# A change to a kernel

A Trainium2 kernel in Tile for eight cores. Each change is traced through the code before it is run; then its result is given, and at the end why.

## The inputs

From the reference program:

~~~python
D_MODEL = 1024
BATCH = 1
SEQ = 1024
DEPTH = 1
ATT_HEADS = 4
ATT_HEAD_DIM = 128
ATT_WIDTH = ATT_HEADS * ATT_HEAD_DIM
IDX_HEADS = 8
IDX_DIM = 64
TOPK_MAX = 256
Q_BLOCK = 128
GLA_HEADS = 4
GLA_DK = 64
GLA_DV = 128
GLA_WIDTH = GLA_HEADS * GLA_DV
GLA_GATE_RANK = 16
GLA_TAU = 16.0
GLA_CHUNK = 64
D_MIX = ATT_WIDTH + GLA_WIDTH
D_FF = ((8 * D_MODEL + 2) // 3 + 255) // 256 * 256
N_MOD = 6
NORM_EPS = 1e-6
IN_SPLITS = (ATT_WIDTH, ATT_WIDTH, ATT_WIDTH,
             IDX_HEADS * IDX_DIM, IDX_DIM, IDX_HEADS,
             GLA_HEADS * GLA_DK, GLA_HEADS * GLA_DK,
             GLA_WIDTH, GLA_WIDTH, GLA_GATE_RANK)
D_IN = sum(IN_SPLITS)
kernel_name = 'hymba_dsa_gla_adaln_block'
_drawn_inputs = setup_float32
def setup_float32(seed: int = 0) -> dict:
    key = jax.random.key(0)
    ks = jax.random.split(key, 16)
    def nrm(k, shape, scale):
        return jax.random.normal(k, shape, jnp.float32) * scale
    return {
        'x': nrm(ks[0], (BATCH, SEQ, D_MODEL), 1.0),
        'c': nrm(ks[1], (BATCH, D_MODEL), 1.0),
        'w_mod': nrm(ks[2], (DEPTH, D_MODEL, N_MOD * D_MODEL), D_MODEL ** -0.5),
        'b_mod': nrm(ks[3], (DEPTH, N_MOD * D_MODEL), 0.02),
        'norm1_g': 1.0 + nrm(ks[4], (DEPTH, D_MODEL), 0.02),
        'w_in': nrm(ks[5], (DEPTH, D_MODEL, D_IN), D_MODEL ** -0.5),
        'w_gate2': nrm(ks[6], (DEPTH, GLA_GATE_RANK, GLA_HEADS * GLA_DK), GLA_GATE_RANK ** -0.5),
        'b_gate2': nrm(ks[7], (DEPTH, GLA_HEADS * GLA_DK), 0.02),
        'att_out_g': 1.0 + nrm(ks[8], (DEPTH, ATT_WIDTH), 0.02),
        'gla_out_g': 1.0 + nrm(ks[9], (DEPTH, GLA_DV), 0.02),
        'w_out': nrm(ks[10], (DEPTH, D_MIX, D_MODEL), D_MIX ** -0.5),
        'norm2_g': 1.0 + nrm(ks[11], (DEPTH, D_MODEL), 0.02),
        'w_gate_up': nrm(ks[12], (DEPTH, D_MODEL, 2 * D_FF), D_MODEL ** -0.5),
        'w_down': nrm(ks[13], (DEPTH, D_FF, D_MODEL), D_FF ** -0.5),
        'final_g': 1.0 + nrm(ks[14], (D_MODEL,), 0.02),
    }
def setup_float32(seed=0):
    import zlib
    import numpy as np
    out = dict(_drawn_inputs(seed))
    spreads = {}
    factors = {'b_gate2': 8.0, 'att_out_g': 7.739, 'gla_out_g': 7.802, 'norm2_g': 4.763, 'final_g': 2.906}
    for name, (base, spread) in spreads.items():
        noise = np.random.default_rng([zlib.crc32(name.encode()), seed]).standard_normal(out[name].shape)
        drawn = base * np.exp(spread * noise) if base else spread * noise
        out[name] = jnp.asarray(drawn.astype(out[name].dtype))
    for name, factor in factors.items():
        out[name] = (out[name] * factor).astype(out[name].dtype)
    return out
def setup_inputs():
    return {k: jnp.asarray(v).astype(jnp.bfloat16) for k, v in setup_float32(0).items()}
~~~

## The kernel

This version passes the check below. Parts that the changes do not touch are left out, as marked.

~~~python
import numpy as np
import concourse.bass as bass
from concourse import mybir
from concourse.libnrt import PhysicalAddress, logical_to_physical_core_id
from concourse.replica_groups import get_dma_mask_from_physical
BF = mybir.dt.bfloat16
F32 = mybir.dt.float32
F32R = mybir.dt.float32r
AF = mybir.ActivationFunctionType
OP = mybir.AluOpType
ET = mybir.EngineType
G = [list(range(8))]
EPS = 1e-6
NROUND = 5
NW = 11
def input_shard_spec():
    return {"x": (None, ("core_a", "core_b", "hbm"), None)}
def _core_table():
    t = np.zeros((8, 128, 24), np.float64)
    pos = np.arange(1024).reshape(8, 128)
    n = pos + 1.0
    p = 256.0 / np.maximum(n, 257.0)
# ... lines 23 to 29 left out
    for r in range(8):
        for j in range(8):
            t[r, :, 8 + j] = 1.0 if j < r else 0.0
            t[r, :, 16 + j] = 1.0 if j == r else 0.0
    return t.reshape(1024, 24).astype(np.float32)
def _const_table():
    i = np.arange(128)
    same = (i[:, None] // 64) == (i[None, :] // 64)
    tri = ((i[:, None] <= i[None, :]) & same).astype(np.float32)
    mid = (i // 64) * 64 + 31
    dmat = tri - ((i[:, None] <= mid[None, :]) & same).astype(np.float32)
    low = (i[None, :] <= i[:, None]).astype(np.float32)
    sel = np.zeros((128, 8), np.float32)
    sel[0:32, 0] = 1.0
# ... lines 44 to 55 left out
def kernel(tc, ins, outs):
    nc = tc.nc
    out = outs[0]
    V, S, T, P, SY = nc.vector, nc.scalar, nc.tensor, nc.gpsimd, nc.sync
    ct_np = _const_table()
    CW = ct_np.shape[1]
# ... lines 62 to 64 left out
    with tc.sbuf_pool(name="sb", bufs=1) as sb, tc.psum_pool(name="ps", bufs=1) as ps:
        order = tc.manual_schedule(engines={ET.PE, ET.DVE, ET.Activation, ET.SP})
        order.__enter__()
        def big():
            return ps.tile([128, 1024], F32, name="big", tag="big", bufs=2)
        def sm(shape=(128, 512), dt=F32):
            return ps.tile(list(shape), dt, name="sm", tag="sm", bufs=2)
        def bank(which):
            return ps.tile([128, 512], F32, name="a" + which, tag="a" + which)
        def jk():
            return sb.tile([128, 1024], BF, name="junk", tag="junk", bufs=2)
        def wait_for(dma, gate):
            tc.add_manual_dep(dma.ins, gate.ins.name, mybir.DependencyInfo(mybir.DependencyClass.Sync, mybir.DependencyReason.DATA), reason="queue order")
        def allgather(dst, src, stream, gate=False):
            with tc.collective(replica_groups=G, shared_outs=[dst], sems=1, stream=stream) as cc:
                (recv,) = cc.sems
                inc = cc.remote_dma_broadcast_einops(dst, src, remote_sem=recv, repeat="R p f -> S p R f")
                if gate:
                    gt_ = sb.tile([1, 1], F32, name="gate", tag="gate", bufs=2)
                    g = tc.keep_in_program_order(P.memset(gt_[:], 0.0))
                cc.wait_inc(recv, inc, acquire=[dst])
            return g if gate else None
        def rsq2(o, parts):
            rsq2_b(o, parts[-1], rsq2_a(parts[:-1]))
        def rsq2_a(parts):
            b = epsc
            for p_ in parts:
                b2 = sb.tile([128, 1], F32, name="b2", tag="b2", bufs=2)
                V.scalar_tensor_tensor(b2[:], p_, 1.0 / 1024, b[:], op0=OP.mult, op1=OP.add)
                b = b2
            return b
        def rsq2_b(o, part, b):
            rsq(o, part, 1.0 / 1024, b[:])
        def rsq(o, v, scale=1.0, bias=None):
            l = sb.tile([128, o.shape[-1]], F32, name="ln", tag=f"ln{o.shape[-1]}", bufs=2)
            S.activation(l[:], v, AF.Ln, scale=scale, bias=0.0 if bias is None else bias)
            S.activation(o, l[:], AF.Exp, scale=-0.5)
        epsc = sb.tile([128, 1], F32, name="epsc")
        P.memset(epsc[:], EPS)
        c80 = sb.tile([128, 1], F32, name="c80")
        P.memset(c80[:], 80.0)
        pid = nc.sync.partition_id()
        x = sb.tile([128, 1024], BF, name="x", tag="x")
        S.dma_start(out=x[:], in_=ins["x"][0])
        identf = sb.tile([128, 128], F32, name="identf")
        S.dma_start(out=identf[:], in_=itab[:, :])
        NV = 77
        cv = sb.tile([8, 128], BF, name="cv")
        S.dma_start(out=cv[:], in_=ins["c"][0].rearrange("(b p) -> b p", p=128))
        vecs = sb.tile([NV, 128], BF, name="vecs")
        P.memset(vecs[0:8, :], 0.0)
        S.dma_start(out=vecs[8:56, :], in_=ins["b_mod"][0].rearrange("(b p) -> b p", p=128))
        S.dma_start(out=vecs[56:64, :], in_=ins["norm1_g"][0].rearrange("(b p) -> b p", p=128))
        S.preload_act_table_set("natural_log_exp_and_others")
        wm1 = sb.tile([128, 8, 256], BF, name="wm1", tag="w", bufs=NW)
        wmod = ins["w_mod"][0].rearrange("(k p) n -> p k n", p=128)
        for k in range(0, 8, 4):
            SY.dma_start(out=wm1[:, k:k + 4, :], in_=wmod[:, k:k + 4, bass.ds(pid * 256, 256)])
        win = ins["w_in"][0].rearrange("(k p) n -> p k n", p=128)
        wi = sb.tile([128, 8, 584], BF, name="wi", tag="kTa")
        for k in (4, 6, 2):
            SY.dma_start(out=wi[:, k:k + 2, :], in_=win[:, k:k + 2, 1536:2120])
        cst = sb.tile([128, CW], F32, name="cst")
        pt = sb.tile([128, 24], F32, name="pt")
        wlr = sb.tile([128, 8, 16], BF, name="wlr")
        SY.dma_start(out=wlr[:], in_=win[:, :, 3656:3672])
        SY.dma_start(out=pt[:], in_=ptab[bass.ds(pid * 128, 128), :])
        wg2 = sb.tile([16, 256], BF, name="wg2")
        bg2 = sb.tile([1, 256], BF, name="bg2")
        queue = []
        def wdma(out_, in_, gate=None):
            d = SY.dma_start(out=out_, in_=in_)
            if gate is not None:
                wait_for(d, gate)
            elif len(queue) >= 4:
                wait_for(d, queue[-4])
            queue.append(d)
        def wload(src, k, n, ks, gate=None):
            t = sb.tile([128, 4096], BF, name="wc", tag="w", bufs=NW)[:, 0:k * n].rearrange("p (k n) -> p k n", k=k)
            for a in range(0, k, ks):
                wdma(t[:, a:a + ks, :], src[:, a:a + ks, :], gate if a == 0 else None)
            return t
        wz = sb.tile([128, 512], BF, name="wz", tag="sl", bufs=2)
        V.memset(wz[:], 0.0)
        identb = sb.tile([128, 128], BF, name="identb")
        V.tensor_copy(identb[:], identf[:])
        onesb = sb.tile([128, 128], BF, name="onesb")
        P.memset(onesb[:], 1.0)
        qiz = sb.tile([128, 8, 128], F32R, name="qiz", tag="fA")
        P.memset(qiz[:].bitcast(F32), 0.0)
        qz = sb.tile([128, 2, 4, 128], BF, name="qz")
# ... lines 156 to 161 left out
        def warm(n):
            p = big()
            for _ in range(n):
                T.matmul(p[:, 0:512], lhsT=wz[:, 0:128], rhs=wz[:], start=True, stop=True)
        warm(2)
        c_p = sm((128, 8), BF)
        T.transpose(c_p[:], cv[:], identb[0:8, 0:8])
        warm(4)
        cf = sb.tile([128, 8], F32, name="cf")
        V.tensor_copy(cf[:], c_p[:])
        ss1 = sb.tile([128, 1], F32, name="ss1")
        V.tensor_tensor_reduce(jk()[:], x[:], x[:], 1.0, 0.0, op0=OP.mult, op1=OP.add, accum_out=ss1[:])
        ec = sb.tile([128, 8], F32, name="ec")
# ... lines 175 to 178 left out
        scf = sb.tile([128, 8], F32, name="scf")
        V.tensor_tensor(scf[:], cf[:], ec[:], op=OP.mult)
        chl = sb.tile([128, 8, 2], BF, name="chl")
        V.tensor_copy(chl[:, :, 0], scf[:])
        V.tensor_tensor(chl[:, :, 1], scf[:], chl[:, :, 0], op=OP.subtract)
        r1 = sb.tile([128, 1], F32, name="r1")
        rsq(r1[:], ss1[:], 1.0 / 1024, epsc[:])
        def mod_gemv(wt, nb, name, gate=False):
            return mod_gather(mod_mm(wt, nb, gate), nb, name, gate)
        def mod_mm(wt, nb, gate=False):
            p = ps.tile([128, nb, 2], F32, name="mp", tag="aA") if gate else sm((128, nb, 2))
            for b in range(nb):
                for k in range(8):
                    T.matmul(p[:, b, :], lhsT=wt[:, k, b * 128:(b + 1) * 128], rhs=chl[:, k, :], start=(k == 0), stop=(k == 7))
            return p
        def mod_gather(p, nb, name, gate=False):
            o = sb.tile([128, nb], F32, name=name)
            V.tensor_reduce(o[:], p[:], axis=mybir.AxisListType.X, op=OP.add)
            every = sb.tile([128, 8, nb], F32, name=name + "e")
            g = allgather(every[:], o[:], name, gate)
            return every, g
        m1_p = mod_mm(wm1, 2, True)
        drf = sb.tile([128, 128], F32, name="drf")
        V.tensor_scalar(drf[:], identf[:], r1[:], None, op0=OP.mult)
        drh = sb.tile([128, 2, 128], BF, name="drh")
        drh_i = V.tensor_copy(drh[:, 0, :], drf[:])
        m1, gate1 = mod_gather(m1_p, 2, "m1", True)
        V.tensor_tensor(drh[:, 1, :], drf[:], drh[:, 0, :], op=OP.subtract)
        vt_p = ps.tile([128, 64], BF, name="vtp", tag="aB")
        T.transpose(vt_p[:], vecs[0:64, :], identb[0:64, 0:64])
        xt_p = [sm(), sm()]
        for k in range(8):
            for u in range(2):
                T.matmul(xt_p[k // 4][:, (k % 4) * 128:(k % 4 + 1) * 128], lhsT=x[:, k * 128:(k + 1) * 128], rhs=drh[:, u, :], start=(u == 0), stop=(u == 1))
        vt = sb.tile([128, NV], F32, name="vt")
        V.tensor_copy(vt[:, 0:64], vt_p[:])
        warm(4)
        wait_for(SY.dma_start(out=wi[:, 0:2, :], in_=win[:, 0:2, 1536:2120]), drh_i)
        w_gqk = sb.tile([128, 4096], BF, name="wc", tag="w", bufs=NW)[:, 0:4096].rearrange("p (k n) -> p k n", k=8)
        SY.dma_start(out=cst[:], in_=ctab[:, :])
        wdma(w_gqk[:, 0:2, :], win[:, 0:2, 2120:2632])
        SY.dma_start(out=vecs[64:72, :], in_=ins["norm2_g"][0].rearrange("(b p) -> b p", p=128))
        SY.dma_start(out=vecs[72:76, :], in_=ins["att_out_g"][0].rearrange("(b p) -> b p", p=128))
        wdma(w_gqk[:, 2:4, :], win[:, 2:4, 2120:2632])
        SY.dma_start(out=vecs[76:77, :], in_=ins["gla_out_g"][0:1, :])
        SY.dma_start(out=wg2[:], in_=ins["w_gate2"][0])
        wdma(w_gqk[:, 4:6, :], win[:, 4:6, 2120:2632])
        SY.dma_start(out=bg2[:], in_=ins["b_gate2"][0:1, :])
        wdma(w_gqk[:, 6:8, :], win[:, 6:8, 2120:2632])
        wk2 = sb.tile([128, 8, 2, 64], BF, name="wk2", tag="pp", bufs=2)
        P.tensor_copy(wk2[:, 4:8], wi[:, 4:8, 512:576].unsqueeze(2).to_broadcast([128, 4, 2, 64]))
        P.tensor_copy(wk2[:, 0:4], wi[:, 0:4, 512:576].unsqueeze(2).to_broadcast([128, 4, 2, 64]))
        m1f = m1[:].rearrange("p r b -> p (r b)")
        sh1 = sb.tile([128, 8], F32, name="sh1")
        A1 = sb.tile([128, 8], F32, name="A1")
        V.tensor_tensor(A1[:], m1f[:, 8:16], vt[:, 16:24], op=OP.add)
        V.scalar_tensor_tensor(A1[:], A1[:], 1.0, vt[:, 56:64], op0=OP.add, op1=OP.mult)
        V.tensor_tensor(sh1[:], m1f[:, 0:8], vt[:, 8:16], op=OP.add)
        hf = sb.tile([128, 8, 128], F32, name="hf", tag="fB")
        hh = sb.tile([128, 8, 128], BF, name="hh", tag="hh")
        hl = sb.tile([128, 8, 128], BF, name="hl", tag="hl")
        for k in range(4):
            S.activation(hf[:, k, :], xt_p[0][:, k * 128:(k + 1) * 128], AF.Identity, scale=A1[:, k:k + 1], bias=sh1[:, k:k + 1])
        for k in range(4, 8):
            V.tensor_scalar(hf[:, k, :], xt_p[1][:, (k - 4) * 128:(k - 3) * 128], A1[:, k:k + 1], sh1[:, k:k + 1], op0=OP.mult, op1=OP.add)
        S.copy(hh[:, 0:4, :], hf[:, 0:4, :])
        V.tensor_copy(hh[:, 4:8, :], hf[:, 4:8, :])
        for E_, s_ in ((V, slice(4, 8)), (V, slice(2, 4)), (P, slice(0, 2))):
            hl_i = E_.tensor_tensor(hl[:, s_, :], hf[:, s_, :], hh[:, s_, :], op=OP.subtract)
        KO = [(u, k) for k0 in (4, 0) for u in (0, 1) for k in range(k0, k0 + 4)]
        HX = (hh, hl)
# ... lines 250 to 253 left out
        ki = sb.tile([128, 128], F32R, name="ki")
        ki_i = V.tensor_copy(ki[:], ki_p)
        kia = sb.tile([128, 8, 128], F32R, name="kia", tag="kia")
        gate2 = allgather(kia[:], ki[:], "ki", True)
        qi_p = [sm(), sm()]
        def qi_mm(t):
            for n, (u, k) in enumerate(KO):
                T.matmul(qi_p[t // 2][:, (t % 2) * 128:(t % 2 + 1) * 128], lhsT=wi[:, k, t * 128:(t + 1) * 128], rhs=HX[u][:, k, :], start=(n == 0), stop=(n == 15))
        def qi_out(t2):
            for d in range(2):
                b0 = slice(64 * d, 64 * d + 64)
                src = qi_p[t2][b0, 0:256].rearrange("p (t i) -> p t i", t=2)
                if t2:
                    V.tensor_copy(qiz[b0, 4 + d::2, :], src)
                else:
                    S.copy(qiz[b0, d:4:2, :], src)
        qi_mm(0)
        qi_mm(1)
        for n, (u, k) in enumerate(KO):
            T.matmul(wx_p, lhsT=HX[u][:, k, :], rhs=wi[:, k, 576:584], start=(n == 0), stop=(n == 15))
        qi_mm(2)
        wx = sb.tile([128, 8], F32, name="wx")
        V.tensor_copy(wx[:], wx_p)
        dw = sb.tile([128, 8, 128], F32R, name="dw", tag="fB")
        for h in range(8):
            V.tensor_scalar(dw[:, h, :], identf[:], wx[:, h:h + 1], None, op0=OP.mult)
        m01 = sb.tile([128, 8, 128], BF, name="m01", tag="pp", bufs=2)
        with tc.issue_after(hl_i.ins):
          for j in range(8):
            P.tensor_scalar(m01[:, j, :], low, pt[:, 16 + j:17 + j], pt[:, 8 + j:9 + j], op0=OP.mult, op1=OP.add)
        m01 = m01[:].rearrange("p a b -> p (a b)")
        cmb = sb.tile([128, 1024], BF, name="cmb", tag="cmb")
        P.tensor_scalar(cmb[:], m01, 1e27, -1e27, op0=OP.mult, op1=OP.add)
        qi_out(0)
        w_gv = wload(win[:, :, 2632:3144], 8, 512, 2, gate=ki_i)
        w_k = wload(win[:, :, 512:1024], 8, 512, 2)
        w_v = wload(win[:, :, 1024:1536], 8, 512, 2)
        wm2 = sb.tile([128, 8, 512], BF, name="wm2", tag="w", bufs=NW)
        for k in range(0, 8, 2):
            wdma(wm2[:, k:k + 2, :], wmod[:, k:k + 2, bass.ds(pid * 512 + 2048, 512)])
        w_q = wload(win[:, :, 0:512], 8, 512, 2)
        w_go = wload(win[:, :, 3144:3656], 8, 512, 2)
        wout = ins["w_out"][0].rearrange("(k p) n -> p k n", p=128)
        wo_g = wload(wout[:, 4:8, :], 4, 1024, 1)
        wo_a = wload(wout[:, 0:4, :], 4, 1024, 1)
        wgus = ins["w_gate_up"][0].rearrange("(k p) n -> p k n", p=128)
        wgu = []
        for h in range(0, 2816, 512):
            w = min(512, 2816 - h)
            wgu.append([wload(wgus[:, :, o + h:o + h + w], 8, w, 2 if w == 512 else 4) for o in (0, 2816)])
        fg = sb.tile([128, 1024], BF, name="fg")
        SY.dma_start(out=fg[:], in_=ins["final_g"][:].unsqueeze(0).to_broadcast([128, 1024]))
        wds = ins["w_down"][0].rearrange("(k p) n -> p k n", p=128)
        wd = []
        for k in range(0, 22, 4):
            nk = min(4, 22 - k)
            wd.append(sb.tile([128, 4096], BF, name="wc", tag="w", bufs=NW)[:, 0:nk * 1024].rearrange("p (k n) -> p k n", k=nk))
        for k in range(0, 22, 2):
            wdma(wd[k // 4][:, k % 4:k % 4 + 2, 0:768], wds[:, k:k + 2, 0:768])
        for k in range(0, 22, 4):
            wdma(wd[k // 4][:, :, 768:1024], wds[:, k:min(k + 4, 22), 768:1024])
        def proj_t(w, n_):
            p = sm()
            for t in range(n_):
                for k in range(8):
                    T.matmul(p[:, t * 128:(t + 1) * 128], lhsT=w[:, k, t * 128:(t + 1) * 128], rhs=hh[:, k, :], start=(k == 0), stop=(k == 7))
            return p
        def proj(w, n_):
            p = sm((128, n_))
            for k in range(8):
                T.matmul(p[:], lhsT=hh[:, k, :], rhs=w[:, k, 0:n_], start=(k == 0), stop=(k == 7))
            return p
        def vt2():
            v2_p = sm((128, NV - 64), BF)
            T.transpose(v2_p[:], vecs[64:NV, :], identb[64:NV, 64:NV])
            S.copy(vt[:, 64:NV], v2_p[:])
        az = sb.tile([128, 256], F32, name="az")
        azr = sb.tile([128, 256], F32R, name="azr")
        rz = sb.tile([128, 256], F32R, name="rz")
        dmr = sb.tile([128, 136], F32R, name="dmr")
        glr = sb.tile([16, 128], BF, name="glr")
        z_p = []
        def gate_a():
            p = sm((16, 128))
            for k in range(8):
                T.matmul(p[:], lhsT=wlr[:, k, :], rhs=hh[:, k, :], start=(k == 0), stop=(k == 7))
            S.copy(glr[:], p[:])
        def gate_a0():
            S.copy(dmr[:, 0:128], dmat)
            S.copy(dmr[:, 128:136], sel)
        def gate_a2():
            z = sm((128, 256))
            T.matmul(z[:], lhsT=glr[:], rhs=wg2[:], start=True, stop=False)
            T.matmul(z[:], lhsT=onesb[0:1, :], rhs=bg2[:], start=False, stop=True)
            z_p.append(z)
        def gate_a3():
            S.activation(az[:], z_p[0][:], AF.Abs)
            S.activation(rz[:], z_p[0][:], AF.Relu, scale=-1.0)
        def gate_a4():
            S.activation(az[:], az[:], AF.Exp, scale=-1.0)
            S.activation(azr[:], az[:], AF.Ln, bias=1.0)
        ep = sb.tile([128, 256], F32, name="ep")
        en = sb.tile([128, 256], F32, name="en")
        ee = sb.tile([128, 2, 8], F32, name="ee")
        kvs = sb.tile([128, 130], F32, name="kvs")
        gb = {}
        def gate_b():
            p_ = big()
            d_p = p_[:, 0:256]
            T.matmul(d_p, lhsT=dmr[:, 0:128], rhs=rz[:], start=True, stop=False)
            T.matmul(d_p, lhsT=dmr[:, 0:128], rhs=azr[:], start=False, stop=True)
            ex_p = p_[:, 512:528].rearrange("p (t e) -> p t e", t=2)
            for t in range(2):
                T.matmul(ex_p[:, t, :], lhsT=rz[:, t * 128:(t + 1) * 128], rhs=dmr[:, 128:136], start=True, stop=False)
                T.matmul(ex_p[:, t, :], lhsT=azr[:, t * 128:(t + 1) * 128], rhs=dmr[:, 128:136], start=False, stop=True)
            gb["d"], gb["e"] = d_p, ex_p
        dd = sb.tile([128, 256], F32, name="dd")
        def gate_b1():
            V.tensor_scalar(dd[:], gb["d"], 960.0, -960.0, op0=OP.min, op1=OP.max)
        def gate_b2():
            S.activation(en[:], dd[:], AF.Exp, scale=1.0 / 16)
            S.activation(ee[:, :, 0:6], gb["e"][:, :, 0:6], AF.Exp, scale=-1.0 / 16)
            S.activation(kvs[:, 128:130], gb["e"][:, :, 6], AF.Copy, scale=-1.0 / 16)
        qe = sb.tile([128, 256], BF, name="qe")
        ke = sb.tile([128, 256], BF, name="ke")
        def proj_into(p, w):
            for k in range(8):
                T.matmul(p, lhsT=hh[:, k, :], rhs=w[:, k, :], start=(k == 0), stop=(k == 7))
        def proj_t_into(p, w, ts=range(4)):
            for t in ts:
                for k in range(8):
                    T.matmul(p[:, t * 128:(t + 1) * 128], lhsT=w[:, k, t * 128:(t + 1) * 128], rhs=hh[:, k, :], start=(k == 0), stop=(k == 7))
        pj = {}
        def proj_a():
            pj["gqk"], pj["gv"] = sm()[:], sm()[:]
            proj_into(pj["gqk"], w_gqk)
            proj_into(pj["gv"], w_gv)
        def proj_b():
            p = big()
            pj["k"], pj["v"] = p[:, 0:512], p[:, 512:1024]
            proj_t_into(pj["k"], w_k, (0, 1))
        def proj_b2():
            proj_t_into(pj["k"], w_k, (2, 3))
            proj_into(pj["v"], w_v)
        def proj_c():
            p = big()
            pj["q"], pj["go"] = p[:, 0:512], p[:, 512:1024]
            proj_t_into(pj["q"], w_q)
        def proj_d():
            proj_into(pj["go"], w_go)
        gqf = sb.tile([128, 512], F32, name="gqf", tag="fB")
        def gla_qk():
            S.copy(gqf[:], pj["gqk"])
        def gla_ke():
            P.tensor_tensor(ke[:], gqf[:, 256:512], en[:], op=OP.mult)
            P.tensor_tensor(qe[:], gqf[:, 0:256], ep[:], op=OP.mult)
        gv = sb.tile([128, 512], BF, name="gv")
        kt = sb.tile([128, 2, 128], BF, name="kt")
        sx = sb.tile([128, 2, 128], BF, name="sx")
        tmpu = sb.tile([128, 2, 128], F32, name="tmpu")
        kva = sb.tile([128, 8, 130], F32, name="kva")
        def gla_v():
            S.copy(gv[:], pj["gv"])
        us = []
        t3 = sb.tile([128, 2, 128], F32, name="t3")
        def gla_u():
            for c in range(2):
                u_p = bank("AB"[c])[:, 0:256].rearrange("p (t v) -> p t v", t=2)
                for t in range(2):
                    for h2 in range(2):
                        T.matmul(u_p[h2 * 64:(h2 + 1) * 64, t, :], lhsT=ke[c * 64:(c + 1) * 64, t * 128 + h2 * 64:t * 128 + (h2 + 1) * 64], rhs=gv[c * 64:(c + 1) * 64, t * 256 + h2 * 128:t * 256 + (h2 + 1) * 128], start=True, stop=True)
                us.append(u_p)
        def gla_s1():
            for t in range(2):
                S.activation(tmpu[:, t, :], us[0][:, t, :], AF.Copy, scale=ee[:, t, 4:5])
                S.activation(t3[:, t, :], us[1][:, t, :], AF.Copy, scale=ee[:, t, 3:4])
            P.tensor_tensor(kvs[:, 0:128].bitcast(BF).rearrange("p (t v) -> p t v", t=2), tmpu[:], t3[:], op=OP.add)
            allgather(kva[:], kvs[:], "kv")
        def gla_s2():
            for t in range(2):
                S.activation(sx[:, t, :], us[0][:, t, :], AF.Copy, scale=ee[:, t, 5:6])
        tr = {}
        def gla_tr():
            t_p = sm((128, 512), BF)
            for t in range(2):
                T.transpose(t_p[:, t * 128:(t + 1) * 128], qe[:, t * 128:(t + 1) * 128], identb[:])
                T.transpose(t_p[:, 256 + t * 128:256 + (t + 1) * 128], ke[:, t * 128:(t + 1) * 128], identb[:])
            tr["t"] = t_p
        def gla_trc():
            t_p = tr["t"]
            S.copy(kt[:].rearrange("p a b -> p (a b)"), t_p[:, 256:512])
            for h2 in range(2):
                for c in range(2):
                    S.activation(qz[64 * h2:64 * h2 + 64, c, h2::2, c * 64:(c + 1) * 64],
                                 t_p[64 * h2:64 * h2 + 64, 0:256].rearrange("p (t i) -> p t i", t=2)[:, :, c * 64:(c + 1) * 64], AF.Copy, scale=0.125)
        at = sb.tile([128, 4, 128], BF, name="at")
        def gla_at_mm():
            at_p = sm()
            for h in range(4):
                for c in range(2):
                    T.matmul(at_p[:, h * 128 + c * 64:h * 128 + c * 64 + 64], lhsT=kt[:, h // 2, :], rhs=qz[:, c, h, c * 64:(c + 1) * 64], start=True, stop=True)
            tr["at"] = at_p
        def gla_at():
            V.tensor_tensor(at[:], tr["at"][:].rearrange("p (h i) -> p h i", h=4), tri.unsqueeze(1).to_broadcast([128, 4, 128]), op=OP.mult)
        sg = sb.tile([128, 512], BF, name="sg")
        eg = sb.tile([128, 512], F32, name="eg")
        goc = sb.tile([128, 512], BF, name="goc")
        def gla_go1():
            S.activation(eg[:], pj["go"], AF.Relu, bias=c80[:])
        def gla_go1b():
            S.copy(goc[:], pj["go"])
        def gla_go2():
            S.activation(eg[:], eg[:], AF.Exp, scale=-1.0, bias=c80[:])
        def gla_go3():
            S.activation(eg[:], eg[:], AF.Ln, bias=1.0)
        def gla_go4():
            S.activation(eg[:], eg[:], AF.Exp, scale=-1.0)
            go_["sg"] = P.tensor_tensor(sg[:], goc[:], eg[:], op=OP.mult).ins
        SCL = 128.0 ** -0.5
        kT = sb.tile([128, 512], BF, name="kT")
        kTa = sb.tile([128, 8, 512], BF, name="kTa", tag="kTa")
        vv = sb.tile([128, 512], BF, name="vv")
        va = sb.tile([128, 8, 512], BF, name="va", tag="va")
        qT = sb.tile([128, 512], BF, name="qT")
        def att_k():
            S.copy(kT[:], pj["k"])
            allgather(kTa[:], kT[:], "k")
        def att_v():
            S.copy(vv[:], pj["v"])
            allgather(va[:], vv[:], "v")
        def att_q():
            S.activation(qT[:], pj["q"], AF.Copy, scale=-SCL)
        md = sb.tile([128, 32], F32, name="md")
        A2 = sb.tile([128, 8], F32, name="A2")
        m2_ = []
        def mod2_a():
            m2_.append(mod_mm(wm2, 4))
        def mod2_a2():
            m2_.append(mod_gather(m2_[0], 4, "m2")[0])
        dga = sb.tile([128, 8, 128], BF, name="dga")
        g1r = sb.tile([128, 1024], BF, name="g1r")
        g2r = sb.tile([128, 1024], BF, name="g2r")
        def mod2_b():
            P.tensor_tensor(md[:], m2_[1][:].rearrange("p r b -> p (r b)"), vt[:, 24:56], op=OP.add)
            P.tensor_scalar(A2[:], md[:, 16:24], 1.0, None, op0=OP.add)
            P.tensor_tensor(A2[:], A2[:], vt[:, 64:72], op=OP.mult)
        def mod2_d(g):
            with tc.issue_after(tr["gd"]):
                tc.keep_in_program_order(P.tensor_tensor(dga[:], identb[:].unsqueeze(1).to_broadcast([128, 8, 128]), md[:, 24 * g:24 * g + 8].unsqueeze(2).to_broadcast([128, 8, 128]), op=OP.mult))
        def rows_mm(g, dsts):
            for j in range(2):
                T.matmul(dsts[j], lhsT=onesb[:], rhs=dga[:, 4 * j:4 * j + 4, :].rearrange("p a b -> p (a b)"), start=True, stop=True)
        gae = sb.tile([128, 2, 8], F32, name="gae")
        def gla_prefix():
            bsv = kva[:, :, 128:130]
            ga = sb.tile([128, 2, 16], F32, name="ga")
            gc = sb.tile([128, 2, 16], F32, name="gc")
            P.memset(ga[:], 0.0)
            P.memset(gc[:], 0.0)
            for t in range(2):
                P.tensor_tensor(ga[:, t, 0:8], bsv[:, :, t], pt[:, 8:16], op=OP.mult)
            P.tensor_tensor(gc[:, :, 0:8], ga[:, :, 0:8], ga[:, :, 1:9], op=OP.add)
            P.tensor_tensor(ga[:, :, 0:8], gc[:, :, 0:8], gc[:, :, 2:10], op=OP.add)
            tr["gi"] = P.tensor_tensor(gc[:, :, 0:8], ga[:, :, 0:8], ga[:, :, 4:12], op=OP.add).ins
            tr["gc"] = gc
        dgj = sb.tile([128, 2, 7, 128], BF, name="dgj", tag="fB")
        def gla_prefix2():
            gx = sb.tile([128, 2, 8], F32, name="gx")
            S.activation(gx[:], tr["gc"][:, :, 1:9], AF.Exp)
            P.tensor_tensor(gae[:], gx[:], pt[:, 8:16].unsqueeze(1).to_broadcast([128, 2, 8]), op=OP.mult)
            for t in range(2):
                tr["gd"] = P.tensor_tensor(dgj[:, t], identb[:].unsqueeze(1).to_broadcast([128, 7, 128]), gae[:, t, 0:7].unsqueeze(2).to_broadcast([128, 7, 128]), op=OP.mult).ins
        def gla_prefix3():
            st_p = sm((128, 256))
            for t in range(2):
                for j in range(7):
                    T.matmul(st_p[:, t * 128:(t + 1) * 128], lhsT=dgj[:, t, j, :], rhs=kva[:, j, t * 64:(t + 1) * 64].bitcast(BF), start=(j == 0), stop=(j == 6))
            tr["st"] = st_p
        base = sb.tile([128, 1024], F32, name="base", tag="base")
        s0 = sb.tile([128, 2, 128], BF, name="s0")
        s1 = sb.tile([128, 2, 128], BF, name="s1")
        go_ = {}
        grs = sb.tile([128, 4], F32, name="grs")
        def gla_st():
            for t in range(2):
                S.activation(s0[:, t, :], tr["st"][:, t * 128:(t + 1) * 128], AF.Copy, scale=ee[:, t, 0:1])
                S.activation(s1[:, t, :], tr["st"][:, t * 128:(t + 1) * 128], AF.Copy, scale=ee[:, t, 2:3])
        def gla_out_a():
            o_p = oB_p[:]
            for h in range(4):
                oh = o_p[:, h * 128:(h + 1) * 128]
                T.matmul(oh, lhsT=at[:, h, :], rhs=gv[:, h * 128:(h + 1) * 128], start=True, stop=False)
                T.matmul(oh, lhsT=qz[:, 1, h, :], rhs=sx[:, h // 2, :], start=False, stop=False)
                T.matmul(oh, lhsT=qz[:, 0, h, :], rhs=s0[:, h // 2, :], start=False, stop=False)
                T.matmul(oh, lhsT=qz[:, 1, h, :], rhs=s1[:, h // 2, :], start=False, stop=True)
            go_["o"] = o_p
        def gla_out_a2():
            o_p = go_["o"]
            gss = sb.tile([128, 4], F32, name="gss")
            for h in range(4):
                S.activation(jk()[:, 0:128], o_p[:, h * 128:(h + 1) * 128], AF.Square, accum_out=gss[:, h:h + 1])
            rsq(grs[:], gss[:], 1.0 / 128, epsc[:])
        gl = sb.tile([128, 512], BF, name="gl")
        ob = sb.tile([128, 512], BF, name="ob")
        def gla_out_b():
            o_p = go_['o']
            for h in range(4):
                S.activation(ob[:, h * 128:(h + 1) * 128], o_p[:, h * 128:(h + 1) * 128], AF.Copy, scale=grs[:, h:h + 1])
        def gla_out_c():
            gt_p = oB_p[:, 0:256].bitcast(BF)
            for h in range(4):
                T.transpose(gt_p[:, h * 128:(h + 1) * 128], gl[:, h * 128:(h + 1) * 128], identb[:])
        glT = sb.tile([128, 512], BF, name="glT")
        def gla_out_c1():
            V.tensor_scalar(glT[:], oB_p[:, 0:256].bitcast(BF), vt[:, 76:77], None, op0=OP.mult)
        def gla_out_c2(j):
            go_["y"] = oB_p if j == 0 else sm()
            for k in range(4):
                T.matmul(go_["y"][:], lhsT=glT[:, k * 128:(k + 1) * 128], rhs=wo_g[:, k, j * 512:(j + 1) * 512], start=(k == 0), stop=(k == 3))
        def gla_out_d(j):
            js = slice(j * 512, (j + 1) * 512)
            V.tensor_tensor(base[:, js], go_["y"][:], g1r[:, js], op=OP.mult)
            P.tensor_tensor(base[:, js], base[:, js], x[:, js], op=OP.add)
# ... lines 577 to 579 left out
        def accum(h):
            for j in range(2):
                T.matmul(acc[j][:], lhsT=dw[:, h, :], rhs=rls[h][:, j * 512:(j + 1) * 512], start=(h == 0), stop=(h == 7))
        for h in range(8):
            if h == 5:
                sps = [sm(), sm()]
                sps = [sps[0][:], sps[1][:]]
            else:
                s_p = big()
                sps = [s_p[:, 0:512], s_p[:, 512:1024]]
            for j in range(2):
                T.matmul(sps[j], lhsT=qiz[:, h, :], rhs=kif[:, j * 512:(j + 1) * 512], start=True, stop=True)
            if h == 1:
                gate_a()
# ... lines 594 to 598 left out
            rl = sb.tile([128, 1024], F32R, name="rl", tag="lm", bufs=3)
            parts = [(rl[:, j * 512:(j + 1) * 512], sps[j], h != 7 or j) for j in range(2)] if h in (5, 7) else [(rl[:], s_p[:], h % 2)]
            for o_, i_, dve in parts:
                if dve:
                    V.tensor_scalar(o_, i_, 0.0, None, op0=OP.max)
                else:
                    S.activation(o_, i_, AF.Relu)
            rls.append(rl)
# ... lines 607 to 620 left out
        scz = sb.tile([128, 1024], F32, name="scz", tag="fA")
        zf = sb.tile([128, 1024], F32, name="zf", tag="kia")
        ssum = sb.tile([128, 2], F32, name="ssum")
        ssq = sb.tile([128, 2], F32, name="ssq")
        halves = [slice(j * 512, (j + 1) * 512) for j in range(2)]
        for j, js in enumerate(halves):
            V.scalar_tensor_tensor(scz[:, js], acc[j][:], 1.0, m01[:, js], op0=OP.mult, op1=OP.mult, accum_out=ssum[:, j:j + 1])
            S.activation(jk()[:, js], scz[:, js], AF.Square, accum_out=ssq[:, j:j + 1])
            P.tensor_tensor(zf[:, js], scz[:, js], cmb[:, js], op=OP.add)
        mean = sb.tile([128, 1], F32, name="mean")
        V.scalar_tensor_tensor(mean[:], ssum[:, 0:1], ssum[:, 1:2], pt[:, 1:2], op0=OP.add, op1=OP.mult)
        nm2 = sb.tile([128, 1], F32, name="nm2")
# ... lines 633 to 635 left out
        var = sb.tile([128, 1], F32, name="var")
        V.scalar_tensor_tensor(var[:], ssq[:, 1:2], pt[:, 1:2], nm2[:], op0=OP.mult, op1=OP.add)
        V.tensor_scalar(var[:], var[:], 1e-20, None, op0=OP.max)
        rs = sb.tile([128, 1], F32, name="rs")
        S.activation(ep[:], dd[:], AF.Exp, scale=-1.0 / 16)
# ... lines 641 to 645 left out
        iw = sb.tile([128, 1], F32, name="iw")
        V.scalar_tensor_tensor(iw[:], rs[:], -1.0, pt[:, 2:3], op0=OP.mult, op1=OP.mult)
        nb = sb.tile([128, 1], F32, name="nb")
        V.scalar_tensor_tensor(nb[:], mean[:], iw[:], pt[:, 3:4], op0=OP.mult, op1=OP.subtract)
        zn = sb.tile([128, 1024], BF, name="zn", tag="pp", bufs=2)
        V.tensor_scalar(zn[:], zf[:], iw[:], nb[:], op0=OP.mult, op1=OP.subtract)
        dl = 4.0 ** -NROUND
        nbh = sb.tile([128, 1], F32, name="nbh")
        V.tensor_scalar(nbh[:], nb[:], -dl - 0.001, None, op0=OP.add)
        tau = sb.tile([128, 3], F32, name="tau", tag="tau", bufs=2)
        V.tensor_scalar(tau[:], rnd[:, 0:3], 0.5, None, op0=OP.add)
        L = sb.tile([128, 1], F32, name="L", tag="L", bufs=2)
        V.memset(L[:], 0.5)
        jz = sb.tile([128, 1024], BF, name="jz", tag="jz", bufs=2)
        jz2 = sb.tile([128, 1024], BF, name="jz2", tag="jz", bufs=2)
        fill = {0: [gla_v, gla_u, mod2_a], 1: [gla_s1, gla_tr, proj_b2], 2: [mod2_a2], 3: [att_k, gla_prefix, proj_c, proj_d], 4: [gla_prefix2, att_v, gla_s2, gla_trc, gla_at_mm]}
        for j in range(NROUND):
            cnt = sb.tile([128, 3], F32, name="cnt", tag="cnt", bufs=2)
            S.activation(jz2[:], zn[:], AF.Sign, scale=-1.0, bias=tau[:, 2:3], accum_out=cnt[:, 2:3])
            for i in range(2):
                V.tensor_scalar(jz[:], zn[:], tau[:, i:i + 1], None, op0=OP.is_le, op1=OP.add, accum_out=cnt[:, i:i + 1])
            d = 4.0 ** -(j + 1)
            mm = sb.tile([128, 1], F32, name="mm", tag="mm", bufs=2)
            jm = sb.tile([128, 3], F32, name="jm", tag="jm", bufs=2)
            if j + 1 < NROUND:
                bs = sb.tile([128, 3], F32, name="bs", tag="bs", bufs=2)
                V.tensor_scalar(bs[:], rnd[:, 3 * (j + 1):3 * (j + 2)], L[:], None, op0=OP.add)
            V.scalar_tensor_tensor(jm[:], cnt[:], 1.0, rnd[:, 3 * NROUND:3 * NROUND + 3], op0=OP.mult, op1=OP.is_ge, accum_out=mm[:])
            if j + 1 < NROUND:
                tau = sb.tile([128, 3], F32, name="tau", tag="tau", bufs=2)
                V.scalar_tensor_tensor(tau[:], mm[:].to_broadcast([128, 3]), -d, bs[:], op0=OP.mult, op1=OP.add)
            Ln = sb.tile([128, 1], F32, name="L", tag="L", bufs=2)
            V.scalar_tensor_tensor(Ln[:], mm[:], -d, L[:], op0=OP.mult, op1=OP.add)
            L = Ln
            for f in fill.get(j, ()):
                f()
        hi = sb.tile([128, 1], F32, name="hi")
        V.tensor_tensor(hi[:], nbh[:], L[:], op=OP.add)
        gt = sb.tile([128, 1024], BF, name="gt", tag="junk", bufs=2)
        V.tensor_scalar(gt[:], zf[:], iw[:], hi[:], op0=OP.mult, op1=OP.is_lt)
        cg = sb.tile([128, 1], F32, name="cg")
# ... lines 687 to 692 left out
        gla_go2()
        oT_p = bank("A")
        oB_p = bank("B")
        lps = {}
        pes, pTs, tps = {}, {}, {}
        def logits(h):
            l_p = big()
            for j in range(2):
                T.matmul(l_p[:, j * 512:(j + 1) * 512], lhsT=qT[:, h * 128:(h + 1) * 128], rhs=kTa[:, 4 * j:4 * j + 4, h * 128:(h + 1) * 128], start=True, stop=True)
            lps[h] = l_p
        logits(0)
# ... lines 704 to 707 left out
        ym = sb.tile([128, 1024], F32, name="ym", tag="fA")
        V.scalar_tensor_tensor(ym[:], gt[:], -1e35, zf[:], op0=OP.mult, op1=OP.add)
        ix = sb.tile([128, 1], F32, name="ix")
        m8 = sb.tile([128, 8], F32, name="m8")
# ... lines 712 to 714 left out
        j8 = sb.tile([128, 8], F32, name="j8")
        thr = sb.tile([128, 1], F32, name="thr")
        V.scalar_tensor_tensor(j8[:], rnd[:, 3 * NROUND + 3:3 * NROUND + 11], ix[:], m8[:], op0=OP.is_equal, op1=OP.mult, accum_out=thr[:])
        V.tensor_scalar(thr[:], thr[:], pt[:, 4:5], -1e26, op0=OP.min, op1=OP.max)
        mb = sb.tile([128, 1024], BF, name="mb", tag="cmb")
        V.tensor_scalar(mb[:], zf[:], thr[:], 1e30, op0=OP.is_lt, op1=OP.mult)
        lms = {}
        def ttr(h):
            lm = sb.tile([128, 1024], F32, name="lm", tag="lm", bufs=3)
            mx = sb.tile([128, 1], F32, name="mx", tag="mx", bufs=2)
            V.tensor_tensor_reduce(lm[:], lps[h][:], mb[:], 1.0, 3e38, op0=OP.add, op1=OP.min, accum_out=mx[:])
            lms[h] = lm, mx
        def ex(h):
            lm, mx = lms[h]
            pe = sb.tile([128, 1024], BF, name="pe", tag="jz", bufs=2)
            lsum = sb.tile([128, 1], F32, name="lsum", tag="lsum", bufs=2)
            S.activation(pe[:], lm[:], AF.Exp, scale=-1.0, bias=mx[:], accum_out=lsum[:])
            pes[h] = pe, lsum
        def dg(h):
            pe, lsum = pes[h]
            V.reciprocal(lsum[:], lsum[:])
            dg2 = sb.tile([128, 128], BF, name="dg2", tag="dg2", bufs=2)
            V.tensor_scalar(dg2[:], identf[:], lsum[:], None, op0=OP.mult)
            pes[h] = pe, dg2
        def trn(h):
            pe, dg2 = pes[h]
            if h == 2:
                t_ = tps["b"]
                tps[h] = [t_[:, 0:512], t_[:, 512:1024]]
            else:
                tps[h] = [sm()[:], sm()[:]]
            for q in range(2):
                for j in range(4):
                    T.matmul(tps[h][q][:, j * 128:(j + 1) * 128], lhsT=pe[:, (4 * q + j) * 128:(4 * q + j + 1) * 128], rhs=dg2[:], start=True, stop=True)
            pTs[h] = sb.tile([128, 1024], BF, name="pT", tag="pp", bufs=2)
        def ca(h):
            S.copy(pTs[h][:, 0:512], tps[h][0])
        def cb(h):
            V.tensor_copy(pTs[h][:, 512:1024], tps[h][1])
        def pv(h):
            for j in range(8):
                T.matmul(oT_p[:, h * 128:(h + 1) * 128], lhsT=va[:, j, h * 128:(h + 1) * 128], rhs=pTs[h][:, j * 128:(j + 1) * 128], start=(j == 0), stop=(j == 7))
        oT = sb.tile([128, 4, 128], BF, name="oT")
        osq = sb.tile([128, 512], BF, name="osq")
        def ot(h):
            hs = slice(h * 128, (h + 1) * 128)
            S.activation(osq[:, hs], oT_p[:, hs], AF.Square)
            V.tensor_scalar(oT[:, h, :], oT_p[:, hs], vt[:, 72 + h:73 + h], None, op0=OP.mult)
        ma = {}
        def warm2(n):
            for _ in range(n):
                T.matmul(ma["p"][:, 0:512], lhsT=identb[:], rhs=x[:, 0:512], start=True, stop=True)
        def att_out(k, cols=(0, 1)):
            for j in cols:
                js = halves[j]
                T.matmul(ma["p"][:, js], lhsT=oT[:, k, :], rhs=wo_a[:, k, js], start=(k == 0), stop=(k == 3))
        def wo_scale(j):
            w_ = wo_a[:, :, halves[j]]
            with tc.issue_after(go_["sg"]):
                tc.keep_in_program_order(P.tensor_tensor(w_, w_, g1r[:, halves[j]].unsqueeze(1).to_broadcast([128, 4, 512]), op=OP.mult))
        ttr(0)
        ex(0)
# ... lines 777 to 791 left out
        cb(0)
        S.copy(g1r[:, 512:1024], oT_p[:])
        wo_scale(1)
        pv(0)
# ... lines 796 to 835 left out
        for h in range(4):
            T.matmul(as_p, lhsT=osq[:, h * 128:(h + 1) * 128], rhs=onesb[:, 0:1], start=(h == 0), stop=(h == 3))
        att_out(3)
        rho = sb.tile([128, 1], F32, name="rho")
        rsq(rho[:], as_p, 1.0 / 512, epsc[:])
        x1 = sb.tile([128, 1024], F32, name="x1", tag="fB")
        x1b = sb.tile([128, 1024], BF, name="x1b", tag="hl")
        xs = sb.tile([128, 3], F32, name="xs")
        for js in halves:
            V.scalar_tensor_tensor(x1[:, js], ma["p"][:, js], rho[:], base[:, js], op0=OP.mult, op1=OP.add)
        S.activation(jk()[:, 0:512], x1[:, 0:512], AF.Square, accum_out=xs[:, 0:1])
        S.activation(jk()[:, 0:256], x1[:, 512:768], AF.Square, accum_out=xs[:, 1:2])
        V.tensor_tensor_reduce(jk()[:, 0:256], x1[:, 768:1024], x1[:, 768:1024], 1.0, 0.0, op0=OP.mult, op1=OP.add, accum_out=xs[:, 2:3])
        x1b_i = P.tensor_copy(x1b[:, 0:512], x1[:, 0:512])
        with tc.issue_after(x1b_i.ins):
            mod2_d(1)
        wp = bank("A")
        def warm3(n):
            for _ in range(n):
                T.matmul(wp[:], lhsT=identb[:], rhs=x[:, 0:512], start=True, stop=True)
        warm3(12)
        r2 = sb.tile([128, 1], F32, name="r2")
        rsq2(r2[:], [xs[:, 0:1], xs[:, 2:3], xs[:, 1:2]])
        V.tensor_copy(x1b[:, 512:1024], x1[:, 512:1024])
        dr2 = sb.tile([128, 128], BF, name="dr2")
        V.tensor_scalar(dr2[:], identf[:], r2[:], None, op0=OP.mult)
        S.preload_act_table_set("silu_and_others")
        h2 = sb.tile([128, 8, 128], BF, name="h2", tag="hh")
        h_p = [sm(), sm()]
        for k in range(8):
            T.matmul(h_p[k // 4][:, (k % 4) * 128:(k % 4 + 1) * 128], lhsT=x1b[:, k * 128:(k + 1) * 128], rhs=dr2[:], start=True, stop=True)
        for k in range(4):
            kk = 4 + k
            V.tensor_scalar(h2[:, k, :], h_p[0][:, k * 128:(k + 1) * 128], A2[:, k:k + 1], md[:, 8 + k:9 + k], op0=OP.mult, op1=OP.add)
            S.activation(h2[:, kk, :], h_p[1][:, k * 128:(k + 1) * 128], AF.Identity, scale=A2[:, kk:kk + 1], bias=md[:, 8 + kk:9 + kk])
        actT = sb.tile([128, 22, 128], BF, name="actT", tag="va")
        for f0 in range(0, 22, 4):
            nf = min(4, 22 - f0)
            g_p = big()
            KS = (0, 4, 1, 5, 2, 6, 3, 7)
            steps = [(u_, f, k) for u_ in range(2) for f in range(nf) for k in KS]
            if f0 == 0:
                steps = [(u_, f, k) for k in KS for u_ in range(2) for f in range(nf)]
            for u_, f, k in steps:
                T.matmul(g_p[:, u_ * 512 + f * 128:u_ * 512 + (f + 1) * 128], lhsT=wgu[f0 // 4][u_][:, k, f * 128:(f + 1) * 128], rhs=h2[:, k, :], start=(k == 0 and (f0 > 0 or f == 0)), stop=(k == 7 and (f0 > 0 or f == nf - 1)))
            sl = sb.tile([128, 512], BF, name="sl", tag="sl", bufs=2)
            S.activation(sl[:, 0:nf * 128], g_p[:, 0:nf * 128], AF.Silu)
            if f0 == 0:
                g2_p = [sm(), sm()]
                rows_mm(1, [p[:] for p in g2_p])
                for j in range(2):
                    S.copy(g2r[:, halves[j]], g2_p[j][:])
            V.tensor_tensor(actT[:, f0:f0 + nf, :].rearrange("p a b -> p (a b)"), g_p[:, 512:512 + nf * 128], sl[:, 0:nf * 128], op=OP.mult)
        S.preload_act_table_set("natural_log_exp_and_others")
        y_p = [bank("A"), bank("B")]
        x2 = sb.tile([128, 1024], F32, name="x2", tag="base")
        fs = sb.tile([128, 3], F32, name="fs")
        y3_p = sm((128, 128))
        cuts = [slice(0, 512), slice(512, 896), slice(896, 1024)]
        ys = [y_p[0][:], y_p[1][:, 0:384], y3_p[:]]
        def down(f, n):
            T.matmul(ys[n], lhsT=actT[:, f, :], rhs=wd[f // 4][:, f % 4, cuts[n]], start=(f == 0), stop=(f == 21))
        for n in range(2):
            for f in range(22):
                down(f, n)
        x2g = sb.tile([128, 1024], F32, name="x2g", tag="fA")
        for n, js in enumerate(cuts):
            if n == 2:
                for f in range(22):
                    down(f, n)
                fb = rsq2_a([fs[:, m:m + 1] for m in range(2)])
# ... lines 907 to 909 left out
            if n == 2:
                V.tensor_tensor(x2g[:, js], x2[:, js], fg[:, js], op=OP.mult)
            else:
                P.tensor_tensor(x2g[:, js], x2[:, js], fg[:, js], op=OP.mult)
        r3 = sb.tile([128, 1], F32, name="r3")
        rsq2_b(r3[:], fs[:, 2:3], fb)
        yo = sb.tile([128, 1024], BF, name="yo", tag="cmb")
        V.tensor_scalar(yo[:, 0:640], x2g[:, 0:640], r3[:], None, op0=OP.mult)
        S.activation(yo[:, 640:1024], x2g[:, 640:1024], AF.Copy, scale=r3[:])
        order.__exit__(None, None, None)
        o3 = out[0].rearrange("(r p) f -> p r f", p=128)
        ya = [sb.tile([128, 4, 1024], BF, name=f"ya{n}", tag="w", bufs=NW) for n in range(2)]
        with tc.collective(replica_groups=G, shared_outs=[t[:] for t in ya], sems=8, stream="y") as cc:
            for arm in tc.SwitchCoreId([ET.Pool, ET.SP, ET.Activation], n=256):
# ... lines 924 to 927 left out
                if rank:
                    to = PhysicalAddress.from_phys(phys[0], node_id=arm.node_id_4)
                    cc.remote_dma(ya[rank // 4][:, rank % 4, :], yo[:], remote_sem=cc.sems[rank], pid=to.pnc, routing_id=to.rid, dma_engine_mask=masks[rank])
                else:
                    cc.wait_entry_barrier(synchronizes=[t[:] for t in ya])
                    SY.dma_start(out=o3[:, 0, :], in_=yo[:])
                    for r in range(1, 8):
                        y_r = ya[r // 4][:, r % 4, :]
                        cc.wait_inc(cc.sems[r], masks[r].bit_count(), acquire=[y_r])
                        (SY if r % 2 else S).dma_start(out=o3[:, r, :], in_=y_r)
~~~

## The check

Each version is built for the chip and then run in the instruction-level simulator with its race detector on. The run must end, and the outputs must be finite and agree with the reference within bounds. A version can fail by a data race, a semaphore race, a deadlock, NaN or inf, wrong values, a read of memory that it has not written, or a refusal by the build. The simulator fills memory that was never written with NaN and refuses most reads of bytes that still belong to an earlier tile. Tile gives a tile its slot at its first write; tiles of one tag take their slots in the order in which the code first writes them, while other ready work may be reordered; a deadlock over slots is found when the kernel is built.

## Change 1, to the kernel above

~~~diff
--- before.py
+++ after.py
@@ -225,6 +225,8 @@
         wdma(w_gqk[:, 4:6, :], win[:, 4:6, 2120:2632])
         SY.dma_start(out=bg2[:], in_=ins["b_gate2"][0:1, :])
         wdma(w_gqk[:, 6:8, :], win[:, 6:8, 2120:2632])
+        w_gv = sb.tile([128, 4096], BF, name="wc", tag="w", bufs=NW)[:, 0:4096].rearrange("p (k n) -> p k n", k=8)
+        wdma(w_gv[:, 0:2, :], win[:, 0:2, 2632:3144])
         wk2 = sb.tile([128, 8, 2, 64], BF, name="wk2", tag="pp", bufs=2)
         P.tensor_copy(wk2[:, 4:8], wi[:, 4:8, 512:576].unsqueeze(2).to_broadcast([128, 4, 2, 64]))
         P.tensor_copy(wk2[:, 0:4], wi[:, 0:4, 512:576].unsqueeze(2).to_broadcast([128, 4, 2, 64]))
@@ -285,7 +287,8 @@
         cmb = sb.tile([128, 1024], BF, name="cmb", tag="cmb")
         P.tensor_scalar(cmb[:], m01, 1e27, -1e27, op0=OP.mult, op1=OP.add)
         qi_out(0)
-        w_gv = wload(win[:, :, 2632:3144], 8, 512, 2, gate=ki_i)
+        for a in range(2, 8, 2):
+            wdma(w_gv[:, a:a + 2, :], win[:, a:a + 2, 2632:3144], ki_i if a == 2 else None)
         w_k = wload(win[:, :, 512:1024], 8, 512, 2)
         w_v = wload(win[:, :, 1024:1536], 8, 512, 2)
         wm2 = sb.tile([128, 8, 512], BF, name="wm2", tag="w", bufs=NW)
@@ -302,7 +305,8 @@
             w = min(512, 2816 - h)
             wgu.append([wload(wgus[:, :, o + h:o + h + w], 8, w, 2 if w == 512 else 4) for o in (0, 2816)])
         fg = sb.tile([128, 1024], BF, name="fg")
-        SY.dma_start(out=fg[:], in_=ins["final_g"][:].unsqueeze(0).to_broadcast([128, 1024]))
+        fgr = sb.tile([1, 1024], BF, name="fgr")
+        SY.dma_start(out=fgr[:], in_=ins["final_g"][:].unsqueeze(0))
         wds = ins["w_down"][0].rearrange("(k p) n -> p k n", p=128)
         wd = []
         for k in range(0, 22, 4):
@@ -853,7 +857,10 @@
         def warm3(n):
             for _ in range(n):
                 T.matmul(wp[:], lhsT=identb[:], rhs=x[:, 0:512], start=True, stop=True)
-        warm3(12)
+        fg_p = [bank("B"), wp]
+        T.matmul(fg_p[0][:], lhsT=onesb[0:1, :], rhs=fgr[:, 0:512], start=True, stop=True)
+        warm3(10)
+        T.matmul(fg_p[1][:], lhsT=onesb[0:1, :], rhs=fgr[:, 512:1024], start=True, stop=True)
         r2 = sb.tile([128, 1], F32, name="r2")
         rsq2(r2[:], [xs[:, 0:1], xs[:, 2:3], xs[:, 1:2]])
         V.tensor_copy(x1b[:, 512:1024], x1[:, 512:1024])
@@ -885,6 +892,8 @@
                 rows_mm(1, [p[:] for p in g2_p])
                 for j in range(2):
                     S.copy(g2r[:, halves[j]], g2_p[j][:])
+                for j in range(2):
+                    S.copy(fg[:, halves[j]], fg_p[j][:])
             V.tensor_tensor(actT[:, f0:f0 + nf, :].rearrange("p a b -> p (a b)"), g_p[:, 512:512 + nf * 128], sl[:, 0:nf * 128], op=OP.mult)
         S.preload_act_table_set("natural_log_exp_and_others")
         y_p = [bank("A"), bank("B")]
~~~

### Trace

1. The diff, hunk by hunk.
 - Hunk 1 creates `w_gv` (tag "w", `bufs=NW` = 11) earlier and loads its k-slices 0:2 on SP.
 - Hunk 2 replaces the `wload` for `w_gv` with three `wdma` calls (slices 2:4, 4:6, 6:8), the first gated by `ki_i`.
 - Hunk 3 adds `fgr` [1, 1024] bf16 (its own tag), and SP now loads that row instead of the broadcast into `fg`.
 - Hunk 4 adds `fg_p = [bank("B"), wp]` (tags aB, aA) and two K=1 matmuls reading `fgr`, and `warm3(12)` becomes `warm3(10)`.
 - Hunk 5 adds two ScalarE copies from `fg_p` into `fg` inside the `f0 == 0` trip.

2. Hunk 1, the slot order of tag "w". The order of first writes before was `wm1`, `w_gqk`, `w_gv`, `w_k`, and so on. `w_gv` is still third; its write only comes sooner. Three of eleven slots are taken then, so no release is needed. In `wdma`, `queue` holds four `w_gqk` loads, so `len(queue) >= 4` is true and the new load waits for `queue[-4]`, the first `w_gqk` load, already issued on SP. No wait points forward.

3. Hunk 2, coverage. `range(2, 8, 2)` gives a = 2, 4, 6; with slice 0:2 from hunk 1, all eight k-slices are written once, from columns 2632:3144 (512 wide). For a = 2 the gate is `ki_i`. For a = 4 `queue[-4]` is the `w_gqk[:, 4:6]` load, and for a = 6 it is the `w_gqk[:, 6:8]` load; both are earlier on SP. `proj_into(pj["gv"], w_gv)` reads the same name with the same `p k n` shape. Nothing wrong in values here.

4. Hunk 4, operand rules. `onesb[0:1, :]` is [1, 128] bf16 and `fgr[:, 0:512]` is [1, 512] bf16, both starting at partition 0. The output is [128, 512] fp32, 2048 bytes, exactly one bank. Each matmul has `start=True, stop=True`, so it overwrites; 1.0 times a bf16 value is exact, and the copy back to bf16 is exact too. The operands are legal and the arithmetic is right.

5. Hunk 4, banks. Does `bank("B")` collide with a live tile? The previous printed tile of aB is `oB_p`; its printed readers, such as `gla_out_d(0)` with `go_["y"] = oB_p`, are called in lines partly left out (796 to 835), which precede this hunk. A PE wait on those readers points backward. The next aB tile is `y_p[1]`, written by `down` after the loop, hence after the `S.copy` that drains `fg_p[0]`. For aA, `wp` is written by `warm3(10)` and then overwritten by the second new matmul; the Trainium skill's PSUM page states that matmuls complete in program order, so the last write stands. `y_p[0]` then waits for the copy. Banks close.

6. Hunk 5 and `fg`. The copies write `fg` halves 0:512 and 512:1024, fully covering it, before `x2g` reads it under the cuts 0:512, 512:896, 896:1024. ScalarE may read fp32 PSUM and write bf16 SBUF. The values reach the right reader.

7. Hunk 3, who writes `fgr` and when. The DMA is on SP, after the whole `wgu` loop. SP is named in `tc.manual_schedule(engines={ET.PE, ET.DVE, ET.Activation, ET.SP})`, so SP issues in written order, and the Trainium skill's DMA page states that a semaphore wait for a DMA is held by the issuing sequencer. So the question is what SP must pass before it reaches the `fgr` load.

8. Counting tag "w" before that load.
 - 1 `wm1`, 2 `w_gqk`, 3 `w_gv`, 4 `w_k`, 5 `w_v`, 6 `wm2`, 7 `w_q`, 8 `w_go`, 9 `wo_g`, 10 `wo_a`.
 - The `wgu` loop runs over h = 0, 512, 1024, 1536, 2048, 2560: six trips of two tiles, numbers 11 to 22.
 - First trip: tile 11 (`wgu[0][0]`) fits the eleventh slot, and tile 12 needs one release.
 - Middle trip, h = 1024: tiles 15 and 16 need four and five releases.
 - Last trip, h = 2560: tile 21 needs ten releases, which tiles 1 to 10 can supply once `att_out(3)` has read `wo_a`. Tile 22 (`wgu[5][1]`) needs an eleventh release.
 Tiles 1 to 10 supply only ten. The eleventh must be a `wgu` tile.

9. When is a `wgu` tile released? Its only printed readers are the gate-up matmuls, `lhsT=wgu[f0 // 4][u_][:, k, ...]`. The first possible release is at the end of the `f0 = 0` group. In PE order that group follows `warm3(10)`, both new matmuls and the `h_p` matmuls.

10. Closing the circle. PE reaches `T.matmul(fg_p[0][:], lhsT=onesb[0:1, :], rhs=fgr[:, 0:512], ...)` and waits for the `fgr` DMA. SP has not issued it: it stands at the load of tile 22, which waits for a slot. That slot needs the `f0 = 0` gate-up matmuls, which are behind the waiting matmul on PE. Before the change, the load at this place filled `fg`, first read by `x2g` after the down projection, long after tile 11 was freed. So the old SP position was harmless and the new reader is too early.

11. Can anything break it? PE is also under the manual schedule, so the gate-up matmuls cannot move ahead. The `fgr` load cannot move ahead of tile 22 on SP for the same reason. An unseen tile of tag "w" would only raise the count. Tile 22 has w = 256, but the slot is still a full [128, 4096] one of the same tag, so its smaller use does not help. The circle stands on every schedule.

12. Space. `fgr` adds 2048 bytes per partition. The total was not formed exactly; the large printed tiles come to roughly 205 KiB of about 208 usable, so a refusal for space is possible but is not established. `_const_table` and `_core_table`, partly left out, do not bear on the finding.

13. Weighing. Hunks 1 and 2 and the bank reuse hold. The new matmul on `fgr` forms a wait cycle PE → `fgr` DMA on SP → slot for `wgu[5][1]` → gate-up matmuls on PE. It is certain on every schedule, whereas the lack of space is only possible. The forecast is a deadlock over slots, most likely found when the kernel is built.

Verdict before the run: it deadlocks (chance of passing: 4 in 100).

### Result

The version deadlocked.

~~~text
concourse.bass_interp.DeadlockException: Deadlock detected!
Tile wc_480 (needed by I-481, InstDMACopy from kernel.py::136) is waiting for a slot of tag 'w' of pool 'sb' (bufs=11); all of that tag's slots are held by wc_427, wc_432, wc_437, wc_442, wc_447, wc_452, wc_457, wc_462, wc_467, wc_472, wc_477.
If the tiles on a line above must be live at the same time, raise bufs= for their tag or give some of them another tag.
Core 0, ins I-482, InstDMACopy from kernel.py::136 deadlocked waiting for instruction I-481, InstDMACopy from kernel.py::136 to start in instruction I-482
Core 0, ins I-485, InstDMACopy from kernel.py::309 deadlocked waiting for instruction I-482, InstDMACopy from kernel.py::136 to start in instruction I-485
Core 0, ins I-492, InstDMACopy from kernel.py::136 deadlocked waiting for instruction I-485, InstDMACopy from kernel.py::309 to start in instruction I-492
Core 0, ins I-492, InstDMACopy from kernel.py::136 deadlocked waiting for instruction I-481, InstDMACopy from kernel.py::136 to start in instruction I-492
Core 0, ins I-495, InstDMACopy from kernel.py::136 deadlocked waiting for instruction I-482, InstDMACopy from kernels/tile_ow
~~~

## Trying a fix

Step 10's circle: wc_427 to wc_477 are tiles 11 to 21, wc_480 is tile 22; I-485 (line 309) is the `fgr` load, behind I-482. The repair must issue it before tile 12 needs a slot; the row fits in `fg`, sparing step 12's extra bytes. The message is cut.

~~~diff
--- before.py
+++ after.py
@@ -300,4 +300,7 @@
         wo_g = wload(wout[:, 4:8, :], 4, 1024, 1)
         wo_a = wload(wout[:, 0:4, :], 4, 1024, 1)
+        fg = sb.tile([128, 1024], BF, name="fg")
+        fgr = fg[0:1, :]
+        SY.dma_start(out=fgr, in_=ins["final_g"][:].unsqueeze(0))
         wgus = ins["w_gate_up"][0].rearrange("(k p) n -> p k n", p=128)
         wgu = []
@@ -305,7 +308,4 @@
             w = min(512, 2816 - h)
             wgu.append([wload(wgus[:, :, o + h:o + h + w], 8, w, 2 if w == 512 else 4) for o in (0, 2816)])
-        fg = sb.tile([128, 1024], BF, name="fg")
-        fgr = sb.tile([1, 1024], BF, name="fgr")
-        SY.dma_start(out=fgr[:], in_=ins["final_g"][:].unsqueeze(0))
         wds = ins["w_down"][0].rearrange("(k p) n -> p k n", p=128)
         wd = []
~~~

SP issues the row load after tile 10, with all needed slots free, so PE passes both new matmuls and reaches the reads that free tile 11. The row now shares `fg`: the ScalarE copies overwrite it only after the matmuls whose PSUM results they read, and no SBUF is added to the original total. The remaining risk is a second fault in the reused banks or in left-out lines, which looks small. Chance of passing: 88 in 100.

The patched version passed the check.

The patched version passed the simulator's check, though it was not run on a chip. The patch cures the fault: the row load precedes every slot wait that needs a gate-up release. It gives up only the separate `fgr` tile. "must issue it before tile 12 needs a slot" is too strict: any place ahead of tile 22's load would do, since tiles 1 to 10 supply the releases for tiles 12 to 21.

## Why change 1 failed

The rule is in the code and in the slot rule stated under the check: SP and PE are both under `tc.manual_schedule`, and a "w" tile past the eleventh gets its slot only when an earlier holder is released. The printed part of the message shows the SP side of the circle: the eleven holders, tile 22 without a slot, and the row load behind it. The PE side is read from the code, since the message is cut, and the patched run bears it out.

On a chip. The build stops while the instructions are being ordered, so no program exists and nothing reaches a chip.

The trace in hindsight. The forecast of a deadlock over slots was right. Steps 8 to 10 decided it and hold: 22 "w" tiles against 11 slots, ten releases available before the new matmul, the eleventh behind it on PE. The message also bears out step 11's claim that SP keeps the row load behind tile 22. Step 12's space doubt rested on an incomplete sum; the patched version makes `fgr` a view of `fg`, so its pass does not settle that doubt. It does show no fault in the simulator with the bank reuse and the earlier `w_gv` load that steps 2 to 6 cleared.

To carry over. When a change makes an engine read a DMA'd tile earlier, list the waits ahead of that load on its issuing queue, slot waits included. Check that none needs an instruction that itself stands behind the new read, whether in the same engine's order or through a wait on another engine.
